# A change to a kernel

A Trainium2 kernel in raw Bass. Each change is traced through the code before it is run; then its result is given, and at the end why.

## The inputs

From the reference program:

~~~python
D_MODEL = 1024
BATCH = 1
SEQ = 512
DEPTH = 2
EPS = 1e-6
D_FF = 2816
GLA_HEADS = 4
GLA_DK = 128
GLA_DV = 256
GLA_GATE_RANK = 16
GLA_GATE_TAU = 16.0
GLA_CHUNK = 64
GLA_QK = GLA_HEADS * GLA_DK
GLA_V = GLA_HEADS * GLA_DV
SSD_HEADS = 16
SSD_HEADDIM = 64
SSD_STATE = 128
SSD_GROUPS = 2
SSD_CONV = 4
SSD_CHUNK = 128
SSD_INNER = SSD_HEADS * SSD_HEADDIM
SSD_BC = SSD_GROUPS * SSD_STATE
SSD_CONV_CH = SSD_INNER + 2 * SSD_BC
HY_IN_SIZES = (GLA_QK, GLA_QK, GLA_V, GLA_V, GLA_GATE_RANK, SSD_INNER, SSD_CONV_CH, SSD_HEADS)
HY_IN_WIDTH = 2 * GLA_QK + 2 * GLA_V + GLA_GATE_RANK + SSD_INNER + SSD_CONV_CH + SSD_HEADS
MIX_WIDTH = GLA_V + SSD_INNER
DSA_HEADS = 16
DSA_Q_RANK = 256
DSA_LATENT = 128
DSA_VDIM = 64
IDX_HEADS = 16
IDX_DIM = 64
TOPK_MAX = 256
Q_BLOCK = 128
REL_BUCKETS = 32
REL_MAX_DIST = 128
kernel_name = 'hybrid_gla_ssd_dsa_macaron'
~~~

The reference program's inputs, by name, type and shape:

~~~text
x: float32 [1, 512, 1024]
ffn_norm_g: float32 [2, 2, 1024]
ffn_w_gate: float32 [2, 2, 1024, 2816]
ffn_w_up: float32 [2, 2, 1024, 2816]
ffn_w_down: float32 [2, 2, 2816, 1024]
mix_norm_g: float32 [2, 1024]
hy_w_in: float32 [1, 1024, 5664]
gla_w_gate2: float32 [1, 16, 512]
gla_b_gate: float32 [1, 512]
gla_norm_g: float32 [1, 1024]
ssd_conv_w: float32 [1, 4, 1536]
ssd_conv_b: float32 [1, 1536]
ssd_dt_bias: float32 [1, 16]
ssd_a_log: float32 [1, 16]
ssd_d: float32 [1, 16]
ssd_norm_g: float32 [1, 1024]
hy_w_out: float32 [1, 2048, 1024]
dsa_w_dq: float32 [1, 1024, 256]
dsa_q_norm_g: float32 [1, 256]
dsa_w_uq: float32 [1, 256, 2048]
dsa_w_dkv: float32 [1, 1024, 128]
dsa_kv_norm_g: float32 [1, 128]
dsa_w_uv: float32 [1, 16, 128, 64]
dsa_w_o: float32 [1, 1024, 1024]
idx_w_q: float32 [1, 256, 1024]
idx_w_k: float32 [1, 1024, 64]
idx_ln_g: float32 [1, 64]
idx_ln_b: float32 [1, 64]
idx_w_w: float32 [1, 1024, 16]
rel_bias: float32 [32, 16]
final_norm_g: float32 [1024]
~~~

## The kernel

This version passes the check below. Parts that the changes do not touch are left out, as marked.

~~~python
from contextlib import ExitStack
import concourse.bass as bass
from concourse import mybir
F32 = mybir.dt.float32
F32R = mybir.dt.float32r
I32 = mybir.dt.int32
I8 = mybir.dt.int8
ALU = mybir.AluOpType
ACT = mybir.ActivationFunctionType
KB = 1024
P = 128
TOK = 512
D = 1024
KT = D // P
TT = TOK // P
# ... lines 16 to 18 left out
GH, GDK, GDV, GRANK, GTAU = 4, 128, 256, 16, 16.0
GVT = GH * GDV // P
SH, SHD, SN, SG, TAPS = 16, 64, 128, 2, 4
SI = SH * SHD
XT = (SI + 2 * SG * SN) // P
# ... lines 24 to 26 left out
HY_Z = HY_G + GRANK
HY_XBC = HY_Z + SI
# ... lines 29 to 31 left out
AH, AL, AV, AQR = 16, 128, 64, 256
# ... lines 33 to 35 left out
LAG, RING = 4, 8
SKEW = 16
EARLY = TT * AH - 8
MASKED, TAKEN = -1e30, -3e38
SLOTS = 4
# ... lines 41 to 43 left out
def build_program(nc, a, out):
    ctx = ExitStack()
    with ctx:
        def sb(name, shape, dt=F32):
            return ctx.enter_context(nc.sbuf_tensor(name, shape, dt))
        def sem(name):
            return ctx.enter_context(nc.semaphore(name))
        x = sb("x", [P, KT, TOK])
        H0 = nc.sbuf_base
        h_hi = sb("h_hi", [P, KT, TOK], F32R)
        h_lo = sb("h_lo", [P, KT, TOK], F32R)
# ... lines 55 to 57 left out
        ident = sb("ident", [P, P])
        ones = sb("ones", [P, P])
        sq = sb("sq", [P, 4, TOK])
        rs = sb("rs", [P, 4, 16])
        rms_rows = sb("rms_rows", [P, TOK])
        gains = sb("gains", [P, 176])
        pcols = sb("pcols", [P, 16])
        ps = ctx.enter_context(nc.psum_tensor("ps", [P, 8, 512], F32))
# ... lines 66 to 68 left out
        def at(name, shape, kb, dt=F32):
            return nc.alloc_sbuf_tensor_at(name, shape, dt, offset=A0 + int(kb * KB))
# ... lines 71 to 92 left out
        tri = at("tri", [P, P], 99)
# ... lines 94 to 97 left out
        xbc = at("xbc", [P, XT, TOK], 0)
        z_gate_tiles = at("z_gate_tiles", [P, SI // P, TOK], 24)
        acum_rows = at("acum_rows", [P, 2, SH, P], 40)
# ... lines 101 to 108 stand in the diff
        osq = at("osq", [P, GH, 2, TOK], 0)
        ysq = at("ysq", [P, KT, TOK], 80)
        rgrp = at("rgrp", [P, SG, TOK], 72)
        xgrp = at("xgrp", [P, SG, TOK], 76)
        toks = at("toks", [P, 2, TT, SH], 98)
        wtok = at("wtok", [P, 2, 2, SH], 98.5)
        acum_dram = nc.dram_tensor("acum_scratch", (SH, TOK), F32).ap()
        bias_rows = at("bias_rows", [P, AH, TOK], 64)
        att_q = at("att_q", [P, AH, TOK], 0)
# ... lines 118 to 137 left out
        stat = at("stat", [P, 4, 8], 99.5)
# ... lines 139 to 145 left out
        NU = {"ffn": 2 * FT + 3 * KT, "mix0": 1 + 8 + 2 * GVT + KT + SI // P + XT + KT, "mix1": 18}
        NX = {"ffn": 3 * KT, "mix0": 2 * KT, "mix1": KT}
        UB, XB, un, xn = {}, {}, 0, KT
# ... lines 149 to 153 left out
        OPS, NORMS, XNORM = {}, {}, {}
# ... lines 155 to 175 left out
        Z_BANKS = (1, 6, 7)
        def SPREAD_BANK(st):
            return 7 if st.startswith("ffn") else 3
        GAIN = {st: KT * int(st[3]) if st.startswith("ffn") else 32 + KT * int(st[3]) for st in STAGES}
# ... lines 180 to 189 left out
        hi_ready, lo_ready, unit_used = sem("hi_ready"), sem("lo_ready"), sem("unit_used")
        consts_ready, iota_ready, mask_steps = sem("consts_ready"), sem("iota_ready"), sem("mask_steps")
        par_landed, cols_landed = sem("par_landed"), sem("cols_landed")
        x_landed = [sem("x_landed_low"), sem("x_landed_high")]
        ffn_gain_landed, ffn_gain_turned = sem("ffn_gain_landed"), sem("ffn_gain_turned")
# ... lines 195 to 201 stand in the diff
        r_silu, z_silu = sem("r_silu"), sem("z_silu")
        wg2_landed = sem("wg2_landed")
        silu_done, mul_done, ahi_done, alo_done = sem("silu_done"), sem("mul_done"), sem("ahi_done"), sem("alo_done")
        sq_ready, sq_added, ss_done = sem("sq_ready"), sem("sq_added"), sem("ss_done")
        rsq_steps, rstd_ready, bc_done = sem("rsq_steps"), sem("rstd_ready"), sem("bc_done")
        omul_done, ohi_done, opnd_ready = sem("omul_done"), sem("ohi_done"), sem("opnd_ready")
# ... lines 208 to 216 left out
        s_dt, s_dta, s_acum, s_scr, s_tok, s_tokev = (sem(n) for n in ("s_dt", "s_dta", "s_acum", "s_scr", "s_tok", "s_tokev"))
        s_acb = [sem("s_acb_even"), sem("s_acb_odd")]
# ... lines 219 to 225 stand in the diff
        d_raw, d_kx, d_cen, d_kc, d_sq, d_ss, d_rs, d_bc = (sem("d_" + n) for n in ("raw", "index_k_raw", "cen", "index_k_centred", "sq", "ss", "rs", "bc"))
        d_mul, d_hi, d_ql, d_kv, d_kn, d_dup, d_tr, d_trev = (sem("d_" + n) for n in ("mul", "hi", "ql", "kv", "index_k", "dup", "tr", "trev"))
        d_tile, d_ix, d_relu, d_acc = sem("d_tile"), sem("d_ix"), sem("d_relu"), sem("d_acc")
        a_log, a_max, a_exp, a_rec, a_nrm, a_tr, a_pt, a_pv, a_o = (sem("a_" + n) for n in (
            "log", "max", "exp", "rec", "nrm", "tr", "probs_T", "pv", "o"))
# ... lines 231 to 236 stand in the diff
        GB_B, GB_N, GB_CB, GB_SN, GB_Q, GB_KV, GB_F, GB_CW = 48, 52, 60, 72, 80, 82, 83, 128
        block = ctx.enter_context(nc.Block())
        @block.sync
        def _(sp):
            def load(n, i, srcs):
                if n >= SLOTS or not isinstance(i, int):
                    sp.wait_ge(lo_ready, n - SLOTS + 1 + 4 * i)
                for dst, src in srcs:
                    sp.dma_start(dst, src).then_inc(raw_landed[n % SLOTS], 16)
# ... lines 246 to 249 left out
            def columns(n, w, c0, tiles, kt=KT):
                with sp.Fori(0, tiles // 4) as i:
                    for j in range(4):
                        load(n + j, i, [(slot(n + j, kt), w[:, :, bass.ds(i * (4 * P) + (c0 + j * P), P)])])
                return n + tiles
# ... lines 255 to 284 left out
            for st in STAGES:
                n = UB[st]
                if st.startswith("ffn"):
                    q = int(st[3])
                    g_src, u_src, d_src = (kp(w[q // 2, q % 2]) for w in (wg, wu, wd))
                    for f0, nf in PHASES:
# ... lines 291 to 301 left out
                        n = columns(n + 2 * nf, d_src[:, f0:f0 + nf, :], 0, KT, nf)
                elif st == "mix0":
                    w = kp(w_in)
                    s0 = slot(n)
                    load(n, 0, [(s0[:, :, 0:32], w[:, :, HY_G:HY_G + 32]),
                                (s0[:, :, 32:64], w[:, :, HY_G:HY_G + 32]),
                                (s0[:, :, DT0:DT0 + SH], w[:, :, HY_DT:HY_DT + SH]),
                                (s0[:, :, DT0 + SH:P], w[:, :, HY_Z:HY_Z + P - DT0 - SH])])
                    n = columns(n + 1, w, HY_Q, 8)
                    for j in range(8):
                        k, c0 = 2 * (j % 4), HY_V + 512 * (j // 4)
                        load(n + j, 0, [(slot(n + j, 2, 512), w[:, k:k + 2, c0:c0 + 512])])
# ... lines 314 to 320 stand in the diff
                    dkv, iw, ww = kp(a["dsa_w_dkv"][0]), kp(a["idx_w_k"][0]), kp(a["idx_w_w"][0])
                    for j in range(2):
# ... lines 323 to 330 left out
                    n = columns(n + 10, kp(a["dsa_w_o"][0]), 0, KT)
# ... lines 332 to 337 left out
        def _(pool):
            pool.memset(ones[:, :], 1.0).then_inc(consts_ready, 1)
            pool.memset(ident[:, :], 0.0).then_inc(consts_ready, 1)
# ... lines 341 to 346 left out
            pool.wait_ge(x_upd, 2 * KT)
            pool.dma_start(line_dram, line[:, :].rearrange("h (o c) -> h o c", o=1).to_broadcast([AH, SKEW, LINE])).then_inc(l_scr, 16)
            if "mix0" in STAGES:
                pool.wait_ge(x_upd, XB["mix0"])
# ... lines 351 to 354 left out
                pool.dma_start(acum_dram, dt_tmp[DT0:DT0 + SH, 2, :]).then_inc(s_scr, 16)
                pool.wait_ge(s_scr, 16)
# ... lines 357 to 363 stand in the diff
            if "mix1" in STAGES:
                pool.wait_ge(x_upd, XB["ffn1"] if "mix0" in STAGES else KT)
                pool.wait_ge(l_scr, 16)
                for j, p0 in enumerate(range(0, P, SKEW)):
                    pool.wait_ge(unit_used, UB["ffn1"] + 7 * (j + 1))
                    lines = bass.AP(tensor=line_dram.tensor, offset=P - 1 - p0, ap=[[LINE - 1, SKEW], [SKEW * LINE, AH], [1, TOK]])
# ... lines 370 to 377 left out
                for r in range(TT * AH):
                    w = P * (r // AH + 1)
                    pool.wait_ge(a_rec, r + 1)
                    q = r % RING
                    pool.tensor_scalar(probs[:, q, 0:w], probs[:, q, 0:w], stat[:, 2, q:q + 1], 1.0,
                                       ALU.mult, ALU.mult).then_inc(a_nrm, 1)
        @block.scalar
        def _(act):
            def produce_hi(n, i=0):
                if n >= NUNITS:
                    return
                s = n % SLOTS
                act.wait_ge(raw_landed[s], LAND[n] + 16 * i)
                if n >= SLOTS:
                    act.wait_ge(unit_used, n - SLOTS + 1 + 4 * i)
                act.activation(w_hi[:, s, :], w_raw[:, s, :], ACT.Copy).then_inc(hi_ready, 1)
            def next_x(st, xc, m):
                act.wait_ge(x_upd, xc + m + 1)
                if st in GAIN:
                    act.activation(h_hi[:, m, :], x[:, m, :], ACT.Copy,
                                   scale=gains[:, GAIN[st] + m:GAIN[st] + m + 1]).then_inc(ohi_done, 1)
# ... lines 399 to 450 left out
            def mix0(nxt):
# ... lines 452 to 475 left out
                for s in range(8):
                    if s % 4 == 3:
                        for i, c in enumerate(V_ORDER):
# ... lines 479 to 482 left out
                            act.activation(gla_v[:, c, 512 * (s // 4):512 * (s // 4) + 512], ps[:, 4 + c, :], ACT.Copy,
                                           scale=rs[:, 1, c:c + 1]).then_inc(v_half_out, 1)
# ... lines 485 to 489 left out
                act.activation(gla_chunk_decay[:, :, :], gla_sums[:, :, :].rearrange("p h (c t) -> p h c t", t=P)[:, :, :, P - 1], ACT.Exp,
                               scale=1.0 / GTAU).then_inc(g_dec, 1)
# ... lines 492 to 499 left out
                act.activation(dt_tmp[R, 0, :], dt_tmp[R, 0, :], ACT.Exp, scale=-1.0).then_inc(s_dt, 1)
                act.wait_ge(s_dt, 2)
                act.activation(dt_tmp[R, 0, :], dt_tmp[R, 0, :], ACT.Ln, bias=1.0).then_inc(s_dt, 1)
                act.activation(pcols[R, 10:11], pcols[R, 9:10], ACT.Exp).then_inc(s_dt, 1)
                for c in range(TT):
                    act.wait_ge(g_o, c + 1)
                    for b in range(2):
                        act.activation(gla_vT[:, 4 * b:4 * b + 4, c * P:(c + 1) * P],
                                       ps[:, 2 + b, :].rearrange("p (m t) -> p m t", m=4), ACT.Copy).then_inc(g_oev, 1)
# ... lines 509 to 516 left out
                n0 = UB["mix0"] + 25
                for m in range(KT):
                    act.wait_ge(h_normed, m + 1)
# ... lines 520 to 528 stand in the diff
                    act.activation(ssd_attn[:, c % 2, :, :], ssd_attn[:, c % 2, :, :], ACT.Exp).then_inc(s_pexp, 1)
                    act.wait_ge(s_wd, c + 1)
                    act.activation(wt[:, 0, :], wt[:, 0, :], ACT.Exp).then_inc(s_w, 1)
                    act.activation(wt[:, 1, :], acum_chunk[:, :, P - 1], ACT.Exp).then_inc(s_ea, 1)
                    act.wait_ge(s_ea, 2 * c + 1)
                    act.activation(acum_chunk, acum_chunk, ACT.Exp).then_inc(s_ea, 1)
                zu = n0 + XT
                def z_gate(m):
# ... lines 537 to 566 stand in the diff
                    act.activation(ysq[:, m, :], xbc[:, m, :], ACT.Square).then_inc(sq_ready, 1)
                n0 = UB["mix0"] + NU["mix0"] - KT
                for m in range(KT):
                    produce_hi(n0 + m + SLOTS)
                    if m == 0:
                        act.wait_ge(bc_done, NORMS["ssd"] + 1)
                        act.activation(rgrp[:, :, :], ps[:, 0:SG, :], ACT.Copy).then_inc(grp_ready, 1)
                    if m:
                        next_x(nxt, XB["mix0"] + KT, m - 1)
                next_x(nxt, XB["mix0"] + KT, KT - 1)
            def mix1(nxt):
# ... lines 578 to 580 left out
                for t in range(1, 4):
                    act.wait_ge(tile_out, 4 + T1 + t)
                    act.activation(sq[:, t - 1, :], q_latent_raw[:, t - 1, :] if t < 3 else kv_raw[:, :], ACT.Square).then_inc(d_raw, 1)
# ... lines 584 to 592 left out
                def q_out(t):
# ... lines 594 to 597 left out
                    dst = index_q[:, t, :] if t < KT else att_q[:, t - KT, :]
                    act.activation(dst, ps[:, 4 + (T1 + t) % 4, :], ACT.Copy,
                                   scale=1.0 if t < KT else float(AL) ** -0.5).then_inc(tile_out, 1)
# ... lines 601 to 613 left out
                NR = TT * AH
# ... lines 615 to 623 left out
                def values_out(k):
                    b, half = k // 2, k % 2
# ... lines 626 to 652 left out
                n0 = n + NU["mix1"] - KT
# ... lines 654 to 685 left out
        def _(dve):
            def produce_lo(n, i=0):
                if n >= NUNITS:
                    return
                s = n % SLOTS
                dve.wait_ge(hi_ready, n + 1 + 4 * i)
                dve.tensor_tensor(w_lo[:, s, :], w_raw[:, s, :], w_hi[:, s, :].bitcast(F32),
                                  ALU.subtract).then_inc(lo_ready, 1)
# ... lines 694 to 708 left out
            def rsqrt(z, c, scale, bank=2, stride=1):
# ... lines 710 to 713 left out
                sums = ps[:, bank, 0:(c - 1) * stride + 1:stride] if z else rs[:, 3, 0:c]
# ... lines 715 to 774 left out
            def add_x(xc, n, i, j, scale, bank=None):
                dve.wait_ge(unit_used, n + 1 + j + 4 * i)
                dve.wait_ge(x_upd, xc)
                xt = x[:, bass.ds(4 * i + j, 1), :] if not isinstance(i, int) else x[:, 4 * i + j:4 * i + j + 1, :]
# ... lines 779 to 821 left out
            def mix0(nxt):
# ... lines 823 to 966 left out
                n0 = n + 25
# ... lines 968 to 986 left out
                hg = SH // SG
                def by_head(t):
                    return t.rearrange("p (h d) -> p h d", h=SH)
                def over_width(w):
                    return w.rearrange("p (h o) -> p h o", o=1).to_broadcast([P, SH, SHD])
                def gaps(c):
                    dve.wait_ge(s_acb[c % 2], 16 * (c // 2 + 1))
                    acum_chunk = acum_rows[:, c % 2, :, :]
                    for h in range(SH):
                        ins = dve.tensor_scalar(ssd_attn[:, c % 2, h, :], acum_chunk[:, h, :], acum_tok[:, c, h:h + 1], 0.0, ALU.subtract, ALU.min)
                    ins.then_inc(s_D, 1)
                    dve.tensor_tensor(wtok[:, c % 2, 0, :], acum_chunk[:, :, P - 1], acum_tok[:, c, :], ALU.subtract).then_inc(s_wd, 1)
                def from_start(c):
                    dve.wait_ge(s_ea, 2 * c + 2)
# ... lines 1001 to 1088 stand in the diff
                gated_low(KT - 1)
                produce_lo(n0 + 2 * TT - 2 + SLOTS)
                dve.wait_ge(sq_ready, KT * (NORMS["ssd"] + 1))
                for w in (2, 1):
                    if w == 1:
                        dve.wait_ge(sq_tree, SG)
                    for g in range(SG):
                        lo = ysq[:, 4 * g:4 * g + w, :]
                        dve.tensor_tensor(lo, lo, ysq[:, 4 * g + w:4 * g + 2 * w, :], ALU.add).then_inc(sq_tree, 1)
                produce_lo(n0 + 2 * TT - 1 + SLOTS)
                rsqrt(NORMS["ssd"], SG * TT, 1.0 / (SI // SG), 1)
                last_updates(XB["mix0"] + KT, n + NU["mix0"] - KT, 1.0, nxt, add_groups)
            def mix1(nxt):
                n = UB["mix1"]
                dve.wait_ge(a_cneg, 2)
                dve.tensor_copy(identr[:, :], ident[:, :]).then_inc(a_const, 1)
                dve.tensor_scalar(cmat[:, :], ident[0:IDIM, 0:IDIM], 1.0 / IDIM, None, ALU.subtract).then_inc(a_const, 1)
# ... lines 1106 to 1166 left out
                for r in range((TT - 1) * IH):
# ... lines 1168 to 1171 left out
                    if h == 0:
                        dve.tensor_scalar(index_scores[:, b, 0:w], sq[:, r % 4, 0:w], wcol, None, ALU.mult).then_inc(d_acc, 1)
                    else:
                        dve.wait_ge(d_acc, r)
                        dve.scalar_tensor_tensor(out=index_scores[:, b, 0:w], in0=sq[:, r % 4, 0:w], scalar=wcol, in1=index_scores[:, b, 0:w],
                                                 op0=ALU.mult, op1=ALU.add).then_inc(d_acc, 1)
                    if b and h == 0:
                        add_causal(b - 1)
                    if b == 1:
# ... lines 1181 to 1188 stand in the diff
                for r in range(NR + 1):
                    b, h = r // AH, r % AH
                    w = P * (b + 1)
                    if r < NR:
                        dve.wait_ge(a_log, r + 1)
                        if r >= RING:
                            dve.wait_ge(a_tr, r - RING + 1)
                        dve.tensor_tensor_reduce(probs[:, r % RING, 0:w], ps[:, r % 2, 0:w], bias_rows[:, h, TOK - w:TOK], -1.0, 3e38,
                                                 ALU.add, ALU.min, stat[:, 0, r % RING:r % RING + 1]).then_inc(a_max, 1)
# ... lines 1198 to 1210 stand in the diff
                        dve.tensor_tensor(o_lo[:, d, c], att_out[:, d, c], o_hi[:, d, c].bitcast(F32), ALU.subtract).then_inc(e_lo, 1)
                dve.wait_ge(e_lo, KT)
                for d in range(KT):
                    c = slice(TOK - P, TOK)
                    dve.wait_ge(ohi_done, OPS["dsa"] + d + 1)
                    dve.tensor_tensor(o_lo[:, d, c], att_out[:, d, c], o_hi[:, d, c].bitcast(F32), ALU.subtract).then_inc(opnd_ready, 1)
                last_updates(XB["mix1"], n + NU["mix1"] - KT, 1.0, nxt)
# ... lines 1218 to 1226 left out
            def mstep(ins):
                ms[0] += 1
                ins.then_inc(mask_steps, 1)
# ... lines 1230 to 1270 left out
        def _(pe):
            def unit(n, bank, rh, rl, nk, i=0, ready=None):
                s = n % SLOTS
                pe.wait_ge(lo_ready, n + 1 + 4 * i)
                for k in range(nk):
                    if ready:
                        ready(k)
                    wh, wl = w_hi[:, s, k * P:(k + 1) * P], w_lo[:, s, k * P:(k + 1) * P]
                    pe.matmul(ps[:, bank, :], wh, rh[:, k, :], start=k == 0, stop=False)
                    pe.matmul(ps[:, bank, :], wh, rl[:, k, :], start=False, stop=False)
                    mm = pe.matmul(ps[:, bank, :], wl, rh[:, k, :], start=False, stop=k == nk - 1)
                mm.then_inc(unit_used, 1)
            def first_units(n, banks, st):
                o = OPS[st]
                def blocks(u, ks):
                    s = (n + u) % SLOTS
                    if ks[0] == 0:
                        pe.wait_ge(lo_ready, n + u + 1)
                    for k in ks:
                        if u == 0:
                            pe.wait_ge(opnd_ready, o + k + 1)
                        wh, wl = w_hi[:, s, k * P:(k + 1) * P], w_lo[:, s, k * P:(k + 1) * P]
                        dst = ps[:, banks[u], :]
                        pe.matmul(dst, wh, h_hi[:, k, :], start=k == 0, stop=False)
                        pe.matmul(dst, wh, h_lo[:, k, :], start=False, stop=False)
                        mm = pe.matmul(dst, wl, h_hi[:, k, :], start=False, stop=k == KT - 1)
                        if k == KT - 1:
                            mm.then_inc(unit_used, 1)
# ... lines 1299 to 1350 left out
            def sums(src, c0, bank=2):
                for t in range(TT):
                    mm = pe.matmul(ps[:, bank, c0 + t:c0 + t + P], src[:, t * P:(t + 1) * P], ones[:, :], start=True, stop=True, skip_group_check=True)
                return mm
            def sumsq_x(st):
                bank = SUM_BANK(st)
# ... lines 1357 to 1360 left out
            def spread(z, banks):
                pe.wait_ge(rstd_ready, z + 1)
                for b, bank in enumerate(banks):
                    for t in range(TT):
                        c = b * TT + t
                        mm = pe.matmul(ps[:, bank, t * P:(t + 1) * P], rs[:, 1, c:c + 1].to_broadcast([P, P]), ident[:, :],
                                       start=True, stop=True, skip_group_check=True)
                mm.then_inc(bc_done, 1)
# ... lines 1369 to 1419 left out
            def mix0(nxt):
# ... lines 1421 to 1443 left out
                def v_unit(s):
# ... lines 1445 to 1447 left out
                    for i, c in enumerate(V_ORDER):
# ... lines 1449 to 1452 left out
                        cc = slice(c * P, (c + 1) * P)
# ... lines 1454 to 1483 left out
                for c in range(TT):
# ... lines 1485 to 1490 left out
                    for m in range(GVT):
                        h, vt = m // 2, m % 2
                        dst = ps[:, 2 + m // 4, (m % 4) * P:(m % 4 + 1) * P]
# ... lines 1494 to 1515 left out
                def blocks(u, bank, ks, rh, rl):
                    if ks[0] == 0:
                        pe.wait_ge(lo_ready, u + 1)
                    for k in ks:
                        wh, wl = w_hi[:, u % SLOTS, k * P:(k + 1) * P], w_lo[:, u % SLOTS, k * P:(k + 1) * P]
                        pe.matmul(ps[:, bank, :], wh, rh[:, k, :], start=k == 0, stop=False)
                        pe.matmul(ps[:, bank, :], wh, rl[:, k, :], start=False, stop=False)
                        mm = pe.matmul(ps[:, bank, :], wl, rh[:, k, :], start=False, stop=k == KT - 1)
                        if k == KT - 1:
                            mm.then_inc(unit_used, 1)
# ... lines 1526 to 1528 left out
                spread(z, [0, 1, 2, 3])
                blocks(n + 24, 4, range(4, KT), h_hi, h_lo)
                n0 = n + 25
                for k in range(KT):
                    pe.wait_ge(opnd_ready, OPS["gla"] + k + 1)
                    for m in range(2):
                        blocks(n0 + m, O_BANK(m), [k], o_hi, o_lo)
                for m in range(2, KT):
                    if m == 3:
                        pe.wait_ge(tile_out, 4 + R0 + GVT)
                    if m >= 4:
# ... lines 1540 to 1619 stand in the diff
                    for t in range(TT):
                        for j in tiles:
                            mm = pe.matmul(ps[:, bank, c0 + t:c0 + t + P], sq[0:rows, j, t * P:(t + 1) * P], ones[0:rows, :],
                                           start=j == tiles[0], stop=j == tiles[-1], skip_group_check=True)
                    return mm
                def latent_spread(bank, c0):
                    for t in range(TT):
                        mm = pe.matmul(ps[:, bank, t * P:(t + 1) * P], rs[:, 1, c0 + t:c0 + t + 1].to_broadcast([P, P]), ident[:, :],
                                       start=True, stop=True, skip_group_check=True)
                    return mm
                for t in range(4):
                    pe.wait_ge(x_upd, XB["mix1"] - 3 + (T1 + t) % 4)
# ... lines 1632 to 1657 left out
                def q_tile(t):
# ... lines 1659 to 1663 left out
                    dst = ps[:, 4 + (T1 + t) % 4, :]
# ... lines 1665 to 1694 left out
                NR = TT * AH
# ... lines 1696 to 1738 left out
                n0 = n + NU["mix1"] - KT
# ... lines 1740 to 1816 left out
~~~

## The check

Each version is built for the chip and then run in the instruction-level simulator with its race detector on. The run must end, and the outputs must be finite and agree with the reference within bounds. A version can fail by a data race, a semaphore race, a deadlock, NaN or inf, wrong values, a read of memory that it has not written, or a refusal by the build. The simulator fills memory that was never written with NaN and refuses most reads of bytes that still belong to an earlier tile.

## Change 1, to the kernel above

~~~diff
--- before.py
+++ after.py
@@ -101,8 +101,8 @@
         ssd_attn = at("ssd_attn", [P, 2, SH, P], 56)
         xdt = at("xdt", [P, SI], 72)
         xdtw = at("xdtw", [P, SI], 76)
-        ssd_B = at("ssd_B", [P, SG, P], 80)
-        ssd_CB = at("ssd_CB", [P, SG, P], 81)
+        ssd_CB = at("ssd_CB", [P, TT, SG, P], 86)
+        ssd_B = at("ssd_B", [P, TT - 1, SG, P], 90)
         ssd_state = at("ssd_state", [P, SI], 82)
         y_hi = at("y_hi", [P, KT, TOK], 40, F32R)
         y_lo = at("y_lo", [P, KT, TOK], 56, F32R)
@@ -195,7 +195,6 @@
         xt_done, par_done, gains_ready = sem("xt_done"), sem("par_done"), sem("gains_ready")
         x_upd = sem("x_upd")
         s_tap0, e_hi, e_lo = sem("s_tap0"), sem("e_hi"), sem("e_lo")
-        y_gated = sem("y_gated")
         sq_paired, sq_tree = sem("sq_paired"), sem("sq_tree")
         rb_ready, gate_scaled, up_scaled = sem("rb_ready"), sem("gate_scaled"), sem("up_scaled")
         grp_ready, grp_steps = sem("grp_ready"), sem("grp_steps")
@@ -219,7 +218,7 @@
         s_conv, s_conved, s_silu = sem("s_conv"), sem("s_conved"), sem("s_silu")
         h_summed, h_normed, h_normed_hi, h_normed_lo = sem("h_summed"), sem("h_normed"), sem("h_normed_hi"), sem("h_normed_lo")
         s_ea, s_pexp, s_wd, s_w, s_D, s_P, s_C = (sem(n) for n in ("s_ea", "s_pexp", "s_wd", "s_w", "s_D", "s_P", "s_C"))
-        s_cbm, s_tr, s_trB, s_Bev, s_xdt, s_xdtw = (sem(n) for n in ("s_cbm", "s_tr", "s_trB", "s_Bev", "s_xdt", "s_xdtw"))
+        s_cb, s_cbm, s_tr, s_trB, s_Bev, s_xdt, s_xdtw = (sem(n) for n in ("s_cb", "s_cbm", "s_tr", "s_trB", "s_Bev", "s_xdt", "s_xdtw"))
         s_y, s_yev, s_st, s_S1, s_S2, s_gate = (sem(n) for n in ("s_y", "s_yev", "s_st", "s_S1", "s_S2", "s_gate"))
         l_landed, l_mm, l_ev, l_scr, t_landed = (sem(n) for n in ("l_landed", "l_mm", "l_ev", "l_scr", "t_landed"))
         uv_landed, a_cneg, a_const = sem("uv_landed"), sem("a_cneg"), sem("a_const")
@@ -231,6 +230,7 @@
         v_mm, v_kept = sem("v_mm"), sem("v_kept")
         k_top, k_mask, k_causal = sem("k_top"), sem("k_mask"), sem("k_causal")
         R0, X0, V_ORDER = 9, 17, (1, 2, 3, 0)
+        CONV = (8, 9, 10, 11) + tuple(range(8))
         T1 = X0 if "mix0" in STAGES else 0
         wg, wu, wd = a["ffn_w_gate"], a["ffn_w_up"], a["ffn_w_down"]
         w_in, w_out = a["hy_w_in"][0], a["hy_w_out"][0]
@@ -314,7 +314,8 @@
                     n = columns(n + 8, w, HY_R, GVT)
                     wo = kp(w_out)
                     n = columns(n, wo[:, 0:KT, :], 0, KT)
-                    n = columns(n, w, HY_XBC, XT)
+                    n = columns(n, w, HY_XBC + SI, 2 * SG)
+                    n = columns(n, w, HY_XBC, SI // P)
                     n = columns(n, w, HY_Z, SI // P)
                     n = columns(n, wo[:, KT:2 * KT, :], 0, KT)
                 else:
@@ -357,7 +358,7 @@
                 pool.wait_ge(x_upd, XB["mix0"] + KT)
                 for c in range(TT):
                     if c >= 2:
-                        pool.wait_ge(s_y, c - 1)
+                        pool.wait_ge(s_y, SG * (c - 1))
                     pool.dma_start(acum_rows[:, c % 2, :, :],
                                    acum_dram[:, c * P:(c + 1) * P].rearrange("(o h) t -> o h t", o=1).to_broadcast([P, SH, P])
                                    ).then_inc(s_acb[c % 2], 16)
@@ -520,9 +521,9 @@
                     act.activation(h_hi[:, m, :], sq[:, m % 4, :], ACT.Copy).then_inc(h_normed_hi, 1)
                     produce_hi(n0 + m + SLOTS)
                 n0 += KT
-                def conv_silu(m):
-                    act.wait_ge(s_conved, m + 1)
-                    act.activation(xbc[:, m, :], sq[:, m % 2, :], ACT.Silu).then_inc(s_silu, 1)
+                def conv_silu(j):
+                    act.wait_ge(s_conved, j + 1)
+                    act.activation(xbc[:, CONV[j], :], sq[:, j % 2, :], ACT.Silu).then_inc(s_silu, 1)
                 def decays(c):
                     acum_chunk, wt = acum_rows[:, c % 2, :, :], wtok[:, c % 2, :, :]
                     act.wait_ge(s_D, c + 1)
@@ -537,30 +538,34 @@
                     act.wait_ge(unit_used, zu + m + 1)
                     act.activation(z_gate_tiles[:, m, :], ps[:, Z_BANKS[m % 3], :], ACT.Silu).then_inc(z_silu, 1)
                 last_tap = GB_CW + XT * (TAPS - 1)
-                for m in range(XT):
-                    produce_hi(n0 + m + SLOTS)
-                    if m >= 2:
-                        act.wait_ge(s_silu, m - 1)
-                    act.wait_ge(unit_used, n0 + m + 1)
-                    act.activation(sq[:, m % 2, :], ps[:, 4 + (X0 + m) % 4, :], ACT.Identity, scale=gains[:, last_tap + m:last_tap + m + 1],
+                for j in range(XT):
+                    m = CONV[j]
+                    produce_hi(n0 + j + SLOTS)
+                    if j >= 2:
+                        act.wait_ge(s_silu, j - 1)
+                    act.wait_ge(unit_used, n0 + j + 1)
+                    act.activation(sq[:, j % 2, :], ps[:, 4 + (X0 + j) % 4, :], ACT.Identity, scale=gains[:, last_tap + m:last_tap + m + 1],
                                    bias=gains[:, GB_CB + m:GB_CB + m + 1]).then_inc(s_tap0, 1)
-                    if m:
-                        conv_silu(m - 1)
-                    if m == 8:
-                        decays(0)
+                    if j:
+                        conv_silu(j - 1)
+                    if j in (3, 5):
+                        decays((j - 3) // 2)
+                    if j == 7:
+                        act.wait_ge(s_trB, 1)
+                        act.activation(ssd_B[:, 0:2, :, :], ps[:, 3, :].rearrange("p (c g n) -> p c g n", c=2, g=SG), ACT.Copy).then_inc(s_Bev, 1)
+                        act.activation(ssd_B[:, 2, :, :], ps[:, 1, 0:SG * P].rearrange("p (g n) -> p g n", g=SG), ACT.Copy).then_inc(s_Bev, 1)
                 n0 += XT
                 conv_silu(XT - 1)
                 produce_hi(n0 + SLOTS)
                 z_gate(0)
                 for c in range(TT):
-                    if c < TT - 1:
-                        decays(c + 1)
-                    produce_hi(n0 + 2 * c + 1 + SLOTS)
-                    if c < TT - 1:
-                        produce_hi(n0 + 2 * c + 2 + SLOTS)
                     if c:
                         z_gate(2 * c)
+                        produce_hi(n0 + 2 * c + SLOTS)
                     z_gate(2 * c + 1)
+                    produce_hi(n0 + 2 * c + 1 + SLOTS)
+                    if c < TT - 2:
+                        decays(c + 2)
                 for m in range(KT):
                     act.wait_ge(s_gate, m + 1)
                     act.activation(y_hi[:, m, :], xbc[:, m, :], ACT.Copy, scale=gains[:, GB_SN + m:GB_SN + m + 1]).then_inc(ohi_done, 1)
@@ -1001,88 +1006,98 @@
                     for g in range(SG):
                         ce = acum_rows[:, c % 2, g * hg:(g + 1) * hg, :]
                         dve.tensor_tensor(ce, ce, xbc[:, 10 + g:11 + g, c * P:(c + 1) * P].to_broadcast([P, hg, P]), ALU.mult).then_inc(s_C, 1)
-                def taps(m):
-                    cv = sq[:, m % 2, :]
-                    dve.wait_ge(s_tap0, m + 1)
+                def taps(j):
+                    m, cv = CONV[j], sq[:, j % 2, :]
+                    dve.wait_ge(s_tap0, j + 1)
                     for back in range(1, TAPS):
                         k = TAPS - 1 - back
                         if back > 1:
-                            dve.wait_ge(s_conv, (TAPS - 2) * m + back - 1)
-                        dve.scalar_tensor_tensor(out=cv[:, back:TOK], in0=ps[:, 4 + (X0 + m) % 4, 0:TOK - back],
+                            dve.wait_ge(s_conv, (TAPS - 2) * j + back - 1)
+                        dve.scalar_tensor_tensor(out=cv[:, back:TOK], in0=ps[:, 4 + (X0 + j) % 4, 0:TOK - back],
                                                  scalar=gains[:, GB_CW + XT * k + m:GB_CW + XT * k + m + 1],
                                                  in1=cv[:, back:TOK], op0=ALU.mult, op1=ALU.add).then_inc(s_conv if k else s_conved, 1)
-                for m in range(XT):
-                    if m:
-                        taps(m - 1)
-                    produce_lo(n0 + m + SLOTS)
-                    if m == 6:
-                        gaps(0)
+                def products(c):
+                    dve.wait_ge(s_pexp, c + 1)
+                    dve.wait_ge(s_cbm, 2)
+                    for g in range(SG):
+                        pmc = ssd_attn[:, c % 2, g * hg:(g + 1) * hg, :]
+                        dve.tensor_tensor(pmc, pmc, ssd_CB[:, c, g:g + 1, :].to_broadcast([P, hg, P]), ALU.mult).then_inc(s_P, 1)
+                def outputs(c):
+                    for g in range(SG):
+                        dve.wait_ge(s_y, SG * c + g + 1)
+                        for m in range(4 * g, 4 * g + 4):
+                            xt = xbc[:, m, c * P:(c + 1) * P]
+                            ins = dve.scalar_tensor_tensor(out=xt, in0=xt, scalar=pcols[:, m:m + 1], in1=ps[:, 4 + g, (m % 4) * P:(m % 4 + 1) * P],
+                                                           op0=ALU.mult, op1=ALU.add)
+                        ins.then_inc(s_yev, 1)
+                for j in range(XT):
+                    if j:
+                        taps(j - 1)
+                    produce_lo(n0 + j + SLOTS)
+                    if j in (1, 3):
+                        gaps(j // 2)
+                    if j == 6:
+                        for b in range(2):
+                            dve.wait_ge(s_cb, b + 1)
+                            dve.tensor_tensor(ssd_CB[:, 2 * b:2 * b + 2, :, :].rearrange("p c g t -> p (c g) t"),
+                                              ps[:, 2 * b, :].rearrange("p (n t) -> p n t", t=P),
+                                              tri[:, :].rearrange("p (o t) -> p o t", o=1).to_broadcast([P, 2 * SG, P]), ALU.mult).then_inc(s_cbm, 1)
+                    if j in (7, 9):
+                        products((j - 7) // 2)
+                    if j in (8, 10):
+                        dve.wait_ge(s_silu, 2 * SG)
+                        from_start((j - 8) // 2)
                 taps(XT - 1)
                 n0 += XT
                 produce_lo(n0 + SLOTS)
-                dve.wait_ge(s_silu, XT)
-                from_start(0)
                 for c in range(TT):
-                    wt, pmc = wtok[:, c % 2, :, :], ssd_attn[:, c % 2, :, :]
-                    dve.wait_ge(s_trB, c + 1)
-                    dve.tensor_tensor(ssd_CB[:, :, :], ps[:, 0, 0:SG * P].rearrange("p (g t) -> p g t", g=SG),
-                                      tri[:, :].rearrange("p (o t) -> p o t", o=1).to_broadcast([P, SG, P]), ALU.mult).then_inc(s_cbm, 1)
-                    if c < TT - 1:
-                        dve.tensor_copy(ssd_B[:, :, :], ps[:, 0, SG * P:2 * SG * P].rearrange("p (g n) -> p g n", g=SG)).then_inc(s_Bev, 1)
+                    wt = wtok[:, c % 2, :, :]
                     dve.wait_ge(s_tr, c + 1)
                     dve.tensor_tensor(by_head(xdt[:, :]), ps[:, 2:4, :].rearrange("p b (h d) -> p (b h) d", d=SHD),
                                       over_width(dt_tok[:, c, :]), ALU.mult).then_inc(s_xdt, 1)
-                    dve.wait_ge(s_w, c + 1)
-                    dve.wait_ge(s_xdt, c + 1)
                     if c < TT - 1:
+                        dve.wait_ge(s_w, c + 1)
+                        dve.wait_ge(s_xdt, c + 1)
                         dve.tensor_tensor(by_head(xdtw[:, :]), by_head(xdt[:, :]), over_width(wt[:, 0, :]), ALU.mult).then_inc(s_xdtw, 1)
-                    dve.wait_ge(s_pexp, c + 1)
-                    dve.wait_ge(s_cbm, c + 1)
-                    for g in range(SG):
-                        dve.tensor_tensor(pmc[:, g * hg:(g + 1) * hg, :], pmc[:, g * hg:(g + 1) * hg, :],
-                                          ssd_CB[:, g:g + 1, :].to_broadcast([P, hg, P]), ALU.mult).then_inc(s_P, 1)
-                    if c < TT - 1:
-                        gaps(c + 1)
-                    if 0 < c < TT - 1:
-                        produce_lo(n0 + 2 * c + SLOTS)
-                    if c == TT - 1:
-                        dve.wait_ge(s_yev, c)
-                        for m in range(SI // P):
-                            dve.wait_ge(z_silu, m + 1)
-                            ins = dve.tensor_tensor(xbc[:, m, 0:c * P], xbc[:, m, 0:c * P], z_gate_tiles[:, m, 0:c * P], ALU.mult)
-                        ins.then_inc(y_gated, 1)
-                    dve.wait_ge(s_y, c + 1)
-                    if c < TT - 1:
-                        if c:
-                            dve.tensor_tensor(by_head(ssd_state[:, :]), by_head(ssd_state[:, :]), over_width(wt[:, 1, :]), ALU.mult).then_inc(s_S1, 1)
-                        dve.wait_ge(s_st, c + 1)
-                        new = ps[:, 2:4, :].rearrange("p b t -> p (b t)")
-                        if c:
-                            dve.wait_ge(s_S1, c)
-                            dve.tensor_tensor(ssd_state[:, :], ssd_state[:, :], new, ALU.add).then_inc(s_S2, 1)
-                        else:
-                            dve.tensor_copy(ssd_state[:, :], new).then_inc(s_S2, 1)
-                        from_start(c + 1)
                     if c == TT - 1:
                         break
-                    for m in range(SI // P):
-                        xt = xbc[:, m, c * P:(c + 1) * P]
-                        ins = dve.scalar_tensor_tensor(out=xt, in0=xt, scalar=pcols[:, m:m + 1],
-                                                       in1=ps[:, 4 + m // 4, (m % 4) * P:(m % 4 + 1) * P],
-                                                       op0=ALU.mult, op1=ALU.add)
-                    ins.then_inc(s_yev, 1)
-                    produce_lo(n0 + 2 * c + 1 + SLOTS)
+                    if c:
+                        products(c + 1)
+                        dve.wait_ge(s_y, SG * (c + 1))
+                        dve.tensor_tensor(by_head(ssd_state[:, :]), by_head(ssd_state[:, :]), over_width(wt[:, 1, :]), ALU.mult).then_inc(s_S1, 1)
+                        produce_lo(n0 + 2 * c + SLOTS)
+                    else:
+                        produce_lo(n0 + 2 * c + 1 + SLOTS)
+                    dve.wait_ge(s_st, c + 1)
+                    new = ps[:, 2:4, :].rearrange("p b t -> p (b t)")
+                    if c:
+                        dve.wait_ge(s_S1, c)
+                        dve.tensor_tensor(ssd_state[:, :], ssd_state[:, :], new, ALU.add).then_inc(s_S2, 1)
+                        from_start(c + 1)
+                        produce_lo(n0 + 2 * c + 1 + SLOTS)
+                    else:
+                        dve.tensor_copy(ssd_state[:, :], new).then_inc(s_S2, 1)
+                    outputs(c)
+                    if c < TT - 2:
+                        gaps(c + 2)
+                def early_gate(m):
+                    dve.wait_ge(s_yev, SG * (TT - 1))
+                    dve.wait_ge(z_silu, m + 1)
+                    xt = xbc[:, m, 0:(TT - 1) * P]
+                    dve.tensor_tensor(xt, xt, z_gate_tiles[:, m, 0:(TT - 1) * P], ALU.mult)
                 def gated_low(m):
                     dve.wait_ge(ohi_done, OPS["ssd"] + m + 1)
                     dve.scalar_tensor_tensor(out=y_lo[:, m, :], in0=xbc[:, m, :], scalar=gains[:, GB_SN + m:GB_SN + m + 1],
                                              in1=y_hi[:, m, :].bitcast(F32), op0=ALU.mult, op1=ALU.subtract).then_inc(opnd_ready, 1)
-                dve.wait_ge(y_gated, 1)
+                for m in range(SI // P):
+                    early_gate(m)
                 last = slice((TT - 1) * P, TOK)
                 for m in range(SI // P):
                     xt = xbc[:, m, last]
+                    dve.wait_ge(s_y, SG * (TT - 1) + m // 4 + 1)
                     dve.scalar_tensor_tensor(out=xt, in0=xt, scalar=pcols[:, m:m + 1], in1=ps[:, 4 + m // 4, (m % 4) * P:(m % 4 + 1) * P],
                                              op0=ALU.mult, op1=ALU.add).then_inc(s_yev, 1)
-                    dve.wait_ge(s_yev, TT + m)
+                    dve.wait_ge(s_yev, SG * (TT - 1) + m + 1)
                     dve.tensor_tensor(xt, xt, z_gate_tiles[:, m, last], ALU.mult).then_inc(s_gate, 1)
                     if m:
                         gated_low(m - 1)
@@ -1181,8 +1196,6 @@
                         select(0, h)
                     if b == 2 and h % 2:
                         select(1, h // 2)
-                    if r % 12 == 10:
-                        produce_lo(n + 6 + r // 12 + SLOTS)
                 add_causal(TT - 2)
                 dve.wait_ge(t_landed, 16 * (P // SKEW))
                 NR = TT * AH
@@ -1198,13 +1211,15 @@
                         if r < 3 * ROUNDS and r % 2 == 0:
                             i = ROUNDS // 2 + r // 2
                             select(1 + i // ROUNDS, i % ROUNDS)
-                    if 1 <= r <= NR:
-                        q = r - 1
+                    k = 1 if r > NR - 4 else 2 if r and r % 2 == 0 else 0
+                    if k:
                         dve.wait_ge(a_exp, r)
-                        if q >= RING:
-                            dve.wait_ge(a_nrm, q - RING + 1)
-                        q = q % RING
-                        dve.reciprocal(stat[:, 2, q:q + 1], stat[:, 1, q:q + 1]).then_inc(a_rec, 1)
+                        if r > RING:
+                            dve.wait_ge(a_nrm, r - RING)
+                        q = (r - k) % RING
+                        dve.reciprocal(stat[:, 2, q:q + k], stat[:, 1, q:q + k]).then_inc(a_rec, k)
+                    if 3 * AH < r < EARLY and r % 2:
+                        produce_lo(n + 10 + (r - 3 * AH) // 2)
                     if EARLY + 1 <= r:
                         d, c = r - EARLY - 1, slice(0, TOK - P)
                         dve.wait_ge(e_hi, d + 1)
@@ -1540,80 +1555,101 @@
                         pe.wait_ge(x_upd, XB["mix0"] + m - 3)
                     unit(n0 + m, O_BANK(m), o_hi, o_lo, KT)
                 n0 += KT
-                for m in range(XT):
-                    if m < 4:
-                        pe.wait_ge(x_upd, XB["mix0"] + KT - 3 + (X0 + m + 3) % 4)
+                for j in range(XT):
+                    if j < 4:
+                        pe.wait_ge(x_upd, XB["mix0"] + KT - 3 + (X0 + j + 3) % 4)
                         pe.wait_ge(h_normed_lo, KT)
                     else:
-                        pe.wait_ge(s_conved, m - 3)
-                    unit(n0 + m, 4 + (X0 + m) % 4, h_hi, h_lo, KT)
+                        pe.wait_ge(s_conved, j - 3)
+                    unit(n0 + j, 4 + (X0 + j) % 4, h_hi, h_lo, KT)
+                    if j == 5:
+                        pe.wait_ge(s_silu, 2 * SG)
+                        for b in range(2):
+                            for c in (2 * b, 2 * b + 1):
+                                cc = slice(c * P, (c + 1) * P)
+                                for g in range(SG):
+                                    k = (c % 2) * SG + g
+                                    mm = pe.matmul(ps[:, 2 * b, k * P:(k + 1) * P], xbc[:, 8 + g, cc], xbc[:, 10 + g, cc],
+                                                   start=True, stop=True, skip_group_check=True)
+                            mm.then_inc(s_cb, 1)
+                        for c in range(TT - 1):
+                            for g in range(SG):
+                                k = (c % 2) * SG + g
+                                mm = pe.transpose(ps[:, (3, 3, 1)[c], k * P:(k + 1) * P], xbc[:, 8 + g, c * P:(c + 1) * P], ident[:, :])
+                        mm.then_inc(s_trB, 1)
                 n0 += XT
-                def z_unit(m):
-                    if m >= 3:
-                        pe.wait_ge(z_silu, m - 2)
-                    unit(n0 + m, Z_BANKS[m % 3], h_hi, h_lo, KT)
-                z_unit(0)
+                def z_part(m, ks):
+                    u, bank = n0 + m, Z_BANKS[m % 3]
+                    if ks[0] == 0:
+                        if m >= 3:
+                            pe.wait_ge(z_silu, m - 2)
+                        else:
+                            pe.wait_ge(s_Bev, 2)
+                    blocks(u, bank, ks, h_hi, h_lo)
+                z_part(0, range(0, KT))
                 pe.wait_ge(s_silu, XT)
                 for c in range(TT):
                     if c:
-                        pe.wait_ge(s_cbm, c)
-                        pe.wait_ge(s_Bev, c)
                         pe.wait_ge(s_S2, c)
+                    else:
+                        pe.wait_ge(s_cbm, 2)
                     cc = slice(c * P, (c + 1) * P)
-                    for g in range(SG):
-                        mm = pe.matmul(ps[:, 0, g * P:(g + 1) * P], xbc[:, 8 + g, cc], xbc[:, 10 + g, cc], start=True, stop=True, skip_group_check=True)
-                    for g in range(SG):
-                        mm = pe.transpose(ps[:, 0, (SG + g) * P:(SG + g + 1) * P], xbc[:, 8 + g, cc], ident[:, :])
-                    mm.then_inc(s_trB, 1)
                     for m in range(SI // P):
                         mm = pe.transpose(ps[:, 2 + m // 4, (m % 4) * P:(m % 4 + 1) * P], xbc[:, m, cc], ident[:, :])
                     mm.then_inc(s_tr, 1)
-                    z_unit(2 * c + 1)
-                    if c < TT - 1:
-                        pe.wait_ge(s_Bev, c + 1)
-                        pe.wait_ge(s_xdtw, c + 1)
-                        for g in range(SG):
-                            mm = pe.matmul(ps[:, 2 + g, :], ssd_B[:, g, :], xdtw[:, g * 512:(g + 1) * 512], start=True, stop=True)
-                        mm.then_inc(s_st, 1)
-                    pe.wait_ge(s_P, 2 * (c + 1))
-                    pe.wait_ge(s_C, 2 * (c + 1))
-                    if c:
-                        pe.wait_ge(s_yev, c)
-                    else:
-                        pe.wait_ge(s_conved, XT)
-                    for h in range(SH):
-                        m = h // 2
-                        dst = ps[(h % 2) * SHD:(h % 2 + 1) * SHD, 4 + m // 4, (m % 4) * P:(m % 4 + 1) * P]
+                    z_part(2 * c + 1, range(0, 4 if c < TT - 1 else KT))
+                    pe.wait_ge(s_xdt, c + 1)
+                    for g in range(SG):
+                        pe.wait_ge(s_P, SG * c + g + 1)
+                        pe.wait_ge(s_C, SG * c + g + 1)
                         if c:
-                            pe.matmul(dst, ssd_state[:, h * SHD:(h + 1) * SHD], acum_rows[:, c % 2, h, :], start=True, stop=False, skip_group_check=True)
-                        mm = pe.matmul(dst, xdt[:, h * SHD:(h + 1) * SHD], ssd_attn[:, c % 2, h, :], start=c == 0, stop=True, skip_group_check=True)
-                    mm.then_inc(s_y, 1)
-                    if c < TT - 1:
-                        z_unit(2 * c + 2)
+                            pe.wait_ge(s_yev, SG * (c - 1) + g + 1)
+                        else:
+                            pe.wait_ge(s_conved, XT)
+                        for h in range(8 * g, 8 * g + 8):
+                            m = h // 2
+                            dst = ps[(h % 2) * SHD:(h % 2 + 1) * SHD, 4 + g, (m % 4) * P:(m % 4 + 1) * P]
+                            if c:
+                                pe.matmul(dst, ssd_state[:, h * SHD:(h + 1) * SHD], acum_rows[:, c % 2, h, :], start=True, stop=False, skip_group_check=True)
+                            mm = pe.matmul(dst, xdt[:, h * SHD:(h + 1) * SHD], ssd_attn[:, c % 2, h, :], start=c == 0, stop=True, skip_group_check=True)
+                        mm.then_inc(s_y, 1)
+                    if c == TT - 1:
+                        break
+                    z_part(2 * c + 1, range(4, KT))
+                    pe.wait_ge(s_xdtw, c + 1)
+                    for g in range(SG):
+                        mm = pe.matmul(ps[:, 2 + g, :], ssd_B[:, c, g, :], xdtw[:, g * 512:(g + 1) * 512], start=True, stop=True)
+                    mm.then_inc(s_st, 1)
+                    z_part(2 * c + 2, range(0, KT))
                 z = NORMS["ssd"]
                 n0 = n + NU["mix0"] - KT
                 half = KT // SG
-                for m in range(KT):
+                def group_blocks(m, ks):
                     u, bank = n0 + m, GROUP_BANKS[m % 3]
-                    if m >= 3:
-                        pe.wait_ge(x_upd, XB["mix0"] + KT + m - 2)
-                    pe.wait_ge(lo_ready, u + 1)
-                    for k in range(KT):
-                        if m == 0:
-                            pe.wait_ge(opnd_ready, OPS["ssd"] + k + 1)
+                    if ks[0] == 0:
+                        pe.wait_ge(lo_ready, u + 1)
+                    for k in ks:
                         dst, st, en = ps[:, bank + k // half, :], k % half == 0, k % half == half - 1
                         wh, wl = w_hi[:, u % SLOTS, k * P:(k + 1) * P], w_lo[:, u % SLOTS, k * P:(k + 1) * P]
                         pe.matmul(dst, wh, y_hi[:, k, :], start=st, stop=False)
                         pe.matmul(dst, wh, y_lo[:, k, :], start=False, stop=False)
                         mm = pe.matmul(dst, wl, y_hi[:, k, :], start=False, stop=en)
-                        if m == 2 and k == half - 1:
-                            spread(z, [0, 1])
-                    mm.then_inc(unit_used, 1)
-                    if m == 1:
-                        pe.wait_ge(sq_tree, 2 * SG)
-                        for g in range(SG):
-                            mm = sums(ysq[:, 4 * g, :], g * TT, 1)
-                        mm.then_inc(ss_done, 1)
+                        if k == KT - 1:
+                            mm.then_inc(unit_used, 1)
+                for k in range(KT):
+                    pe.wait_ge(opnd_ready, OPS["ssd"] + k + 1)
+                    for m in range(2):
+                        group_blocks(m, [k])
+                group_blocks(2, range(0, 4))
+                pe.wait_ge(sq_tree, 2 * SG)
+                for g in range(SG):
+                    mm = sums(ysq[:, 4 * g, :], g * TT, 1)
+                mm.then_inc(ss_done, 1)
+                group_blocks(2, range(4, KT))
+                spread(z, [0, 1])
+                for m in range(3, KT):
+                    pe.wait_ge(grp_steps, 3 * (m - 3) + 2)
+                    group_blocks(m, range(KT))
             def mix1(nxt):
                 n = UB["mix1"]
                 def latent_sums(rows, tiles, bank, c0):
~~~

### Trace

1. The hunks in order.
 - Layout: `ssd_CB` becomes `[P, TT, SG, P]` (4 KiB) at 86 and `ssd_B` `[P, TT - 1, SG, P]` (3 KiB) at 90. `ssd_state` stays at 82.
 - Semaphores: `y_gated` goes and `s_cb` comes. `CONV` puts conv tiles 8 to 11 first.
 - Sync: the `HY_XBC` columns load in two runs, in the `CONV` order.
 - Pool: the `acum_rows` reload waits `s_y` at `SG * (c - 1)`.
 - Scalar: conv runs by `j`, `decays` move earlier, `ssd_B` is evacuated at `j == 7`, and the z loop is reordered.
 - Vector: new `products`, `outputs` and `early_gate`; `s_y`, `s_yev` counted per group; the last chunk gated per tile.
 - mix1 vector: four `produce_lo` calls move, and reciprocals go in pairs.
 - Tensor: C·B and B transposes for all chunks after `j == 5`; z units split; `s_y` per group; the final projection by `group_blocks`.

2. Load order. `columns(n, w, HY_XBC + SI, 2 * SG)` loads 4 tiles and then 8 follow. Unit `n0+0` holds tile 8, `n0+3` tile 11 and `n0+4` tile 0, matching `CONV`. Gains are indexed by `m` and semaphores by `j` in both `taps` and the tap0 activation. Consistent.

3. Does the early block at `j == 5` find its operands and banks? It waits `s_silu, 2 * SG` = 4, which is tiles 8 to 11. The matmuls write banks 0 and 2, the transposes banks 3 and 1. By `j == 3` the tensor queue has waited for `x_upd` up to `XB["mix0"] + KT`, so the previous projection was read out. Vector reads banks 0 and 2 before `s_cbm` 2; scalar reads banks 3 and 1 before `s_Bev` 2. `z_part(0)` uses bank 1 after `s_Bev` 2, and the first transposes into banks 2 and 3 follow both waits. `ssd_B[:, 2]` comes from the 256 columns of bank 1 that c=2 filled. Closed.

4. Does the conv phase deadlock? `s_silu` 4 needs `conv_silu(3)`, issued in scalar's `j=4`, needing `taps(3)` in vector's `j=4`. Ahead of that vector runs `gaps(0)` and `gaps(1)`, which need only the pool's DMAs for c=0 and 1. `decays(0)` at `j=3` needs `gaps(0)` at `j=1`. Vector's `j=6` waits `s_cb`, after tensor unit 5, whose predecessor `s_conved` 2 is met. No cycle.

5. Main loop, first, middle and last trips. At c=0 the y groups need `s_P` 1, 2 and `s_C` 1, 2, made at `j=7` and `j=8`. Vector's `produce_lo(n0 + 5)` needs scalar's `z_gate(1)`, which needs the second half of `z_part(1)`, issued by tensor before `s_st` 1; that half needs nothing from the blocked point. `outputs(0)` raises `s_yev` to 2 and `gaps(2)` follows after `s_y` 2, so slot 0 of `ssd_attn` is free. The pool's reload waited `s_y` 2.
 At c=1, `products(2)` needs `decays(2)`, which scalar runs after `z_gate(1)`. `s_y` 4 then needs `s_P` 4, `s_C` 4 and `s_yev` 2, all met. At c=3, tensor waits `s_S2` 3, `s_P` 7 and 8, `s_C` 7 and 8, and `s_yev` 5 and 6, and all arrive. The loop ends.

6. `xdt` at the turn from c to c+1: vector writes it after `s_tr` c+1, and the tensor queue issued those transposes after the c groups. The Trainium skill's TensorE page states that matmuls start and complete in program order, so the old reads are over. Closed.

7. Last chunk: which buffers are reused once only group 0 is done? Vector now waits `s_y, SG * (TT - 1) + m // 4 + 1`, which is 7 for m=0..3 and 8 for m=4..7. The value 7 comes from h=7; h=8..15 of c=3 can still be running.
 - `y_hi` tiles 0 to 3 occupy 40 to 48 KiB, `acum_rows` slot 0, while c=3 uses slot 1 (48 to 56). Tile 4 waits `s_gate` 5, after `s_y` 8. Closed.
 - `y_lo` tiles 0 to 3 occupy 56 to 64, `ssd_attn` slot 0; later tiles likewise follow `s_y` 8. Closed.
 - PSUM: group 0 is read in bank 4 while group 1 writes bank 5. Closed.

8. That leaves `ysq = at("ysq", [P, KT, TOK], 80)`, 2 KiB a tile: tile 0 at 80 to 82, tile 1 at 82 to 84, tile 2 at 84 to 86, tile 3 at 86 to 88. `ssd_state` is 82 to 86; heads 0..7 are columns 0..511 (82 to 84) and heads 8..15 columns 512..1023 (84 to 86). So `ysq` tile 2 is exactly the state that group 1 reads.

9. Is the write of tile 2 held until group 1 ends? Scalar's body is `act.wait_ge(s_gate, m + 1)`, the `y_hi` copy, then `act.activation(ysq[:, m, :], xbc[:, m, :], ACT.Square)`; by the line numbers nothing stands between. For m=2 it needs `s_gate` 3. Vector reaches that after `s_y` 7 and its own `s_yev` 9. `early_gate` waits `z_silu` 8, but `z_part(7, range(0, KT))` is issued before both y groups, so that does not cover group 1. `s_P` 8 and `s_C` 8 were raised back at c=2 and say nothing about the reads.
 The reader is `pe.matmul(dst, ssd_state[:, h * SHD:(h + 1) * SHD], ...)` for h=8..15 with c=3. No semaphore leads from those reads to scalar's write. The removed code waited one `s_y` count covering all 16 heads. Tile 1 covers only heads 0..7, finished at 7; tiles 3 to 6 cover `ssd_CB` and `ssd_B`, whose readers are earlier. Tile 2 alone stays unordered.

10. Remaining places. `group_blocks` gets m=0 and 1 block by block, and m>=3 waits `grp_steps`; the body of `add_groups` is left out. In mix1 the moved `produce_lo` calls run at r=49, 51, 53, 55 and give `n+10` to `n+13`, the same units as the removed r=10, 22, 34, 46. Reciprocal pairs up to r=60 cover 58 and 59, then singles cover 60 to 63; `a_nrm, r - RING` guards both slots, with `a_rec` at most one entry behind.

11. The order of load, banks and counts holds, and no hang shows. The one fault is scalar's write of `ysq` tile 2 over state heads 8..15 while tensor may still read them. Timing may often let the reads win, but nothing orders them and the detector is on. A data race is forecast.

Verdict before the run: it fails with a data race (chance of passing: 9 in 100).

### Result

The version failed with a data race.

~~~text
RaceCondition: Single-core race (core 0)
WRITE(ysq_85) without proper synchronization with prior op READ(ssd_state_81) which is PE instruction #3310, but this WRITE is only synchronized with PE instructions through #3309.
Prior Instruction I-10975 :  PE Matmult wait:S[s_yev]>=6 out=[dt.float32@ps_set+2560:[[4096, 64], [1, 128]]] in=[dt.float32@acum_rows_75_set+3072:[[4096, 128], [1, 128]], dt.float32@ssd_state_81_set+512:[[1024, 128], [1, 64]]] start_tensor_calc=True stop_tensor_calc=False tile_size=(128, 64) tile_position=(0, 0) 
Current Instruction I-2335 : ACT Activation out=[dt.float32@ysq_85_set+1024:[[4096, 128], [1, 512]]] in=[dt.float32@xbc_73_set+1024:[[6144, 128], [1, 512]], 0, 1, 0] func=ActivationFunctionType.Square  update:S[sq_ready]++1
~~~

## Trying a fix

Step 9 found this fault: `ysq_85` +1024 is tile 2, written by ACT; `ssd_state_81` +512 is head 8, read by PE #3310 into bank 5 (`ps` +2560). Ordering reaches only #3309, group 0's end. ACT needs `s_y` 8 before tile 2.

~~~diff
--- before.py
+++ after.py
@@ -570,4 +570,6 @@
                     act.wait_ge(s_gate, m + 1)
                     act.activation(y_hi[:, m, :], xbc[:, m, :], ACT.Copy, scale=gains[:, GB_SN + m:GB_SN + m + 1]).then_inc(ohi_done, 1)
+                    if m == 2:
+                        act.wait_ge(s_y, SG * TT)
                     act.activation(ysq[:, m, :], xbc[:, m, :], ACT.Square).then_inc(sq_ready, 1)
                 n0 = UB["mix0"] + NU["mix0"] - KT
~~~

`s_y` reaches 8 on the last matmul of group 1, so every read of heads 8 to 15 precedes tile 2. Those matmuls need `s_P` 8, `s_C` 8 and `s_yev` 6, none of which waits for this activation, so no cycle arises. No space or count changes. The remaining risk is a fault hidden behind this one, likely in `group_blocks`, whose `GROUP_BANKS` and `add_groups` are left out. Chance of passing: 82 in 100.

The patched version passed the check.

The run confirms that the wait for `s_y` 8 clears the reported race and that no other fault trips the check; the patched version was not run on a chip. The wait cures the fault. It gives up the overlap of group 1 with scalar's square of tile 2 and `y_hi` tile 3 behind it. Swapping the offsets of `ssd_state` and `ssd_CB` might serve instead, but rests on left-out lines and is untried. The forecast's remaining risk in `group_blocks` was a guess at left-out lines.

## Why change 1 failed

The rule is from the code and the message: a write must be ordered after every earlier read of those bytes, by a wait or a chain of waits when the reader runs on another engine. The kernel before the change had the same overlap, but one `s_y` increment then followed all 16 heads, so a wait on it covered both groups.

On a chip the engines are ordered only by semaphores (Trainium skill, the architecture page), so the state could be overwritten while still being read; how often is not run.

The trace in hindsight. The forecast of a data race was right. Step 9 decided it, on the addresses worked out in step 8. Step 6 miscounts: the write of `xdt` in trip c+1 waits `s_tr` for c+2; the transposes that bring it to c+1 are issued before the c groups. Its conclusion stands with the count corrected. Step 1 is also loose: the C·B products cover all chunks, but the B transposes run over `range(TT - 1)`, chunks 0 to 2 only; the forecast does not rest on it. Steps 3 and 10 rested partly on left-out lines: earlier bank use and `add_groups`. The patched version shows that no other fault there trips the check, and that step 5's freedom from deadlock holds in the simulator with the added wait; it settles nothing about the chip.

To carry over. When a completion count covering a whole pass is split into parts, list every buffer that overlaps what each part uses, and check that its writer is ordered after the last part that uses those bytes.
